# Rework of the second layer's softmax combine: when it is issued, which engine does each scaling, and how the output accumulator is evacuated

A Trainium2 kernel in Tile, reviewed for correctness before it was run.

## The reference

~~~python
import math
import jax, jax.numpy as jnp
from jax import lax
import numpy as np
D_MODEL = 1024
BATCH = 1
SEQ = 2048
DEPTH = 2
CHUNK = 64
HEAD_DIM = 64
ROPE_THETA = 10000.0
EPS = 1e-6
NEG_INF = -1e30
A_Q_HEADS = 8
A_KV_HEADS = 2
A_WINDOW = 128
A_WIN_CHUNKS = A_WINDOW // CHUNK
B_HEADS = 8
B_PREV_CHUNKS = 8
B_MAX_REL = 128
C_HEADS = 8
C_V_DIM = 2 * HEAD_DIM
Q_BLOCK = 128
A_Q = A_Q_HEADS * HEAD_DIM
A_KV = A_KV_HEADS * HEAD_DIM
A_W = A_Q
B_W = B_HEADS * HEAD_DIM
EVEN_IN = A_Q + 2 * A_KV + A_W + 4 * B_W
EVEN_MIX = A_W + B_W
C_QK = C_HEADS * 2 * HEAD_DIM
C_W = C_HEADS * C_V_DIM
ODD_IN = 2 * C_QK + 2 * C_W
N_EVEN = (DEPTH + 1) // 2
N_ODD = DEPTH // 2
EVEN_SIZES = (A_Q, A_KV, A_KV, A_W, B_W, B_W, B_W, B_W)
kernel_name = "chunk_causal_hybrid_swa_relbias_diffattn"
def rms_norm(x, g):
    xf = x.astype(jnp.float32)
    y = xf * lax.rsqrt(jnp.mean(xf * xf, axis=-1, keepdims=True) + EPS)
    return (y * g.astype(jnp.float32)).astype(x.dtype)
def rope_tables(seq):
    inv = 1.0 / (ROPE_THETA ** (jnp.arange(0, HEAD_DIM, 2, dtype=jnp.float32) / HEAD_DIM))
    ang = jnp.arange(seq, dtype=jnp.float32)[:, None] * inv[None, :]
    return jnp.cos(ang), jnp.sin(ang)
def apply_rope(x, cos, sin):
    x1, x2 = jnp.split(x.astype(jnp.float32), 2, axis=-1)
    c = cos[None, :, None, :]
    s = sin[None, :, None, :]
    return jnp.concatenate([x1 * c - x2 * s, x2 * c + x1 * s], axis=-1).astype(x.dtype)
def to_chunks(t):
    b, s = t.shape[0], t.shape[1]
    return t.reshape(b, s // CHUNK, CHUNK, *t.shape[2:])
def chunk_band(t, n_prev):
    nc = t.shape[1]
    tp = jnp.pad(t, ((0, 0), (n_prev, 0), (0, 0), (0, 0), (0, 0)))
    band = jnp.stack([tp[:, j:j + nc] for j in range(n_prev + 1)], axis=2)
    return band.reshape(t.shape[0], nc, (n_prev + 1) * CHUNK, *t.shape[3:])
def band_valid(nc, n_prev):
    c = jnp.arange(nc)[:, None]
    j = jnp.arange(n_prev + 1)[None, :]
    return jnp.repeat((c - n_prev + j) >= 0, CHUNK, axis=1)
def sliding_window_sink_attention(q, k, v, sinks):
    b, s = q.shape[0], q.shape[1]
    nc = s // CHUNK
    g = A_Q_HEADS // A_KV_HEADS
    qc = to_chunks(q).reshape(b, nc, CHUNK, A_KV_HEADS, g, HEAD_DIM)
    kb = chunk_band(to_chunks(k), A_WIN_CHUNKS)
    vb = chunk_band(to_chunks(v), A_WIN_CHUNKS)
    scores = jnp.einsum('bcqhgd,bclhd->bchgql', qc, kb).astype(jnp.float32) / math.sqrt(HEAD_DIM)
    valid = band_valid(nc, A_WIN_CHUNKS)[None, :, None, None, None, :]
    scores = jnp.where(valid, scores, NEG_INF)
    sink = sinks.astype(jnp.float32).reshape(A_KV_HEADS, g)[None, None, :, :, None, None]
    sink = jnp.broadcast_to(sink, scores.shape[:-1] + (1,))
    probs = jax.nn.softmax(jnp.concatenate([scores, sink], axis=-1), axis=-1)[..., :-1]
    out = jnp.einsum('bchgql,bclhd->bcqhgd', probs.astype(v.dtype), vb)
    return out.reshape(b, s, A_Q_HEADS * HEAD_DIM)
def chunked_relbias_attention(q, k, v, rel_table):
    b, s = q.shape[0], q.shape[1]
    nc = s // CHUNK
    band_len = (B_PREV_CHUNKS + 1) * CHUNK
    qc = to_chunks(q)
    kb = chunk_band(to_chunks(k), B_PREV_CHUNKS)
    vb = chunk_band(to_chunks(v), B_PREV_CHUNKS)
    scores = jnp.einsum('bcqhd,bclhd->bhcql', qc, kb).astype(jnp.float32) / math.sqrt(HEAD_DIM)
    qpos = B_PREV_CHUNKS * CHUNK + jnp.arange(CHUNK)
    kpos = jnp.arange(band_len)
    rel = jnp.clip(qpos[:, None] - kpos[None, :], -B_MAX_REL, B_MAX_REL) + B_MAX_REL
    bias = rel_table.astype(jnp.float32)[:, rel]
    scores = scores + bias[None, :, None, :, :]
    valid = band_valid(nc, B_PREV_CHUNKS)[None, None, :, None, :]
    probs = jax.nn.softmax(jnp.where(valid, scores, NEG_INF), axis=-1)
    out = jnp.einsum('bhcql,bclhd->bcqhd', probs.astype(v.dtype), vb)
    return out.reshape(b, s, B_HEADS * HEAD_DIM)
def differential_attention(q1, q2, k1, k2, v, lam):
    b, s = q1.shape[0], q1.shape[1]
    nb = s // Q_BLOCK
    scale = 1.0 / math.sqrt(HEAD_DIM)
    kchunk = jnp.arange(s) // CHUNK
    def block(i):
        start = i * Q_BLOCK
        qb1 = lax.dynamic_slice_in_dim(q1, start, Q_BLOCK, axis=1)
        qb2 = lax.dynamic_slice_in_dim(q2, start, Q_BLOCK, axis=1)
        qchunk = (start + jnp.arange(Q_BLOCK)) // CHUNK
        mask = (kchunk[None, :] <= qchunk[:, None])[None, None]
        s1 = jnp.einsum('bqhd,bkhd->bhqk', qb1, k1).astype(jnp.float32) * scale
        s2 = jnp.einsum('bqhd,bkhd->bhqk', qb2, k2).astype(jnp.float32) * scale
        p1 = jax.nn.softmax(jnp.where(mask, s1, NEG_INF), axis=-1)
        p2 = jax.nn.softmax(jnp.where(mask, s2, NEG_INF), axis=-1)
        a = p1 - lam * p2
        return jnp.einsum('bhqk,bkhd->bqhd', a.astype(v.dtype), v)
    out = lax.map(block, jnp.arange(nb))
    return jnp.transpose(out, (1, 0, 2, 3, 4)).reshape(b, s, C_HEADS, C_V_DIM)
def even_layer(x, norm_g, w_in, w_out, a_qn, a_kn, a_sinks, b_qn, b_kn, b_rel, cos, sin):
    b, s, _ = x.shape
    h = rms_norm(x, norm_g)
    proj = h @ w_in
    cuts = [int(c) for c in np.cumsum(EVEN_SIZES)[:-1]]
    aq, ak, av, ag, bq, bk, bv, bg = jnp.split(proj, cuts, axis=-1)
    aq = apply_rope(rms_norm(aq.reshape(b, s, A_Q_HEADS, HEAD_DIM), a_qn), cos, sin)
    ak = apply_rope(rms_norm(ak.reshape(b, s, A_KV_HEADS, HEAD_DIM), a_kn), cos, sin)
    av = av.reshape(b, s, A_KV_HEADS, HEAD_DIM)
    ya = sliding_window_sink_attention(aq, ak, av, a_sinks) * jax.nn.silu(ag)
    bq = rms_norm(bq.reshape(b, s, B_HEADS, HEAD_DIM), b_qn)
    bk = rms_norm(bk.reshape(b, s, B_HEADS, HEAD_DIM), b_kn)
    bv = bv.reshape(b, s, B_HEADS, HEAD_DIM)
    yb = chunked_relbias_attention(bq, bk, bv, b_rel) * jax.nn.silu(bg)
    y = jnp.concatenate([ya, yb], axis=-1) @ w_out
    return x + y
def odd_layer(x, norm_g, w_in, w_out, qn, kn, lq1, lk1, lq2, lk2, subln_g, cos, sin, lambda_init):
    b, s, _ = x.shape
    h = rms_norm(x, norm_g)
    proj = h @ w_in
    q, k, v, gate = jnp.split(proj, [C_QK, 2 * C_QK, 2 * C_QK + C_W], axis=-1)
    q = rms_norm(q.reshape(b, s, C_HEADS, 2, HEAD_DIM), qn)
    k = rms_norm(k.reshape(b, s, C_HEADS, 2, HEAD_DIM), kn)
    q1 = apply_rope(q[:, :, :, 0], cos, sin)
    q2 = apply_rope(q[:, :, :, 1], cos, sin)
    k1 = apply_rope(k[:, :, :, 0], cos, sin)
    k2 = apply_rope(k[:, :, :, 1], cos, sin)
    v = v.reshape(b, s, C_HEADS, C_V_DIM)
    lam = (jnp.exp(jnp.sum(lq1.astype(jnp.float32) * lk1.astype(jnp.float32)))
           - jnp.exp(jnp.sum(lq2.astype(jnp.float32) * lk2.astype(jnp.float32)))
           + lambda_init)
    o = differential_attention(q1, q2, k1, k2, v, lam)
    o = rms_norm(o, subln_g) * (1.0 - lambda_init)
    y = (o.reshape(b, s, C_W) * jax.nn.silu(gate)) @ w_out
    return x + y
def setup_inputs(seed: int = 0) -> dict:
    key = jax.random.key(seed)
    ks = jax.random.split(key, 24)
    f32 = jnp.float32
    def gain(k, shape):
        return jnp.ones(shape, f32) + 0.02 * jax.random.normal(k, shape, f32)
    return {
        "x": jax.random.normal(ks[0], (BATCH, SEQ, D_MODEL), f32),
        "ev_norm": gain(ks[1], (N_EVEN, D_MODEL)),
        "ev_w_in": jax.random.normal(ks[2], (N_EVEN, D_MODEL, EVEN_IN), f32) * D_MODEL ** -0.5,
        "ev_w_out": jax.random.normal(ks[3], (N_EVEN, EVEN_MIX, D_MODEL), f32) * EVEN_MIX ** -0.5,
        "ev_a_q_norm": gain(ks[4], (N_EVEN, HEAD_DIM)),
        "ev_a_k_norm": gain(ks[5], (N_EVEN, HEAD_DIM)),
        "ev_a_sinks": jax.random.normal(ks[6], (N_EVEN, A_Q_HEADS), f32),
        "ev_b_q_norm": gain(ks[7], (N_EVEN, HEAD_DIM)),
        "ev_b_k_norm": gain(ks[8], (N_EVEN, HEAD_DIM)),
        "ev_b_rel_bias": 0.5 * jax.random.normal(ks[9], (N_EVEN, B_HEADS, 2 * B_MAX_REL + 1), f32),
        "od_norm": gain(ks[10], (N_ODD, D_MODEL)),
        "od_w_in": jax.random.normal(ks[11], (N_ODD, D_MODEL, ODD_IN), f32) * D_MODEL ** -0.5,
        "od_w_out": jax.random.normal(ks[12], (N_ODD, C_W, D_MODEL), f32) * C_W ** -0.5,
        "od_q_norm": gain(ks[13], (N_ODD, HEAD_DIM)),
        "od_k_norm": gain(ks[14], (N_ODD, HEAD_DIM)),
        "od_lambda_q1": 0.1 * jax.random.normal(ks[15], (N_ODD, HEAD_DIM), f32),
        "od_lambda_k1": 0.1 * jax.random.normal(ks[16], (N_ODD, HEAD_DIM), f32),
        "od_lambda_q2": 0.1 * jax.random.normal(ks[17], (N_ODD, HEAD_DIM), f32),
        "od_lambda_k2": 0.1 * jax.random.normal(ks[18], (N_ODD, HEAD_DIM), f32),
        "od_subln": gain(ks[19], (N_ODD, C_V_DIM)),
    }
def reference(x, ev_norm, ev_w_in, ev_w_out, ev_a_q_norm, ev_a_k_norm, ev_a_sinks,
              ev_b_q_norm, ev_b_k_norm, ev_b_rel_bias, od_norm, od_w_in, od_w_out,
              od_q_norm, od_k_norm, od_lambda_q1, od_lambda_k1, od_lambda_q2,
              od_lambda_k2, od_subln):
    cos, sin = rope_tables(x.shape[1])
    for layer in range(DEPTH):
        i = layer // 2
        if layer % 2 == 0:
            x = even_layer(x, ev_norm[i], ev_w_in[i], ev_w_out[i], ev_a_q_norm[i],
                           ev_a_k_norm[i], ev_a_sinks[i], ev_b_q_norm[i], ev_b_k_norm[i],
                           ev_b_rel_bias[i], cos, sin)
        else:
            lambda_init = 0.8 - 0.6 * math.exp(-0.3 * layer)
            x = odd_layer(x, od_norm[i], od_w_in[i], od_w_out[i], od_q_norm[i], od_k_norm[i],
                          od_lambda_q1[i], od_lambda_k1[i], od_lambda_q2[i], od_lambda_k2[i],
                          od_subln[i], cos, sin, lambda_init)
    return x
_drawn_inputs = setup_inputs
def setup_inputs(seed=0):
    import zlib
    import numpy as np
    out = dict(_drawn_inputs(seed))
    spreads = {}
    factors = {'ev_norm': 8.0,
     'ev_a_q_norm': 8.0,
     'ev_a_k_norm': 8.0,
     'ev_a_sinks': 8.0,
     'ev_b_q_norm': 8.0,
     'ev_b_k_norm': 8.0,
     'ev_b_rel_bias': 2.875,
     'od_norm': 3.695,
     'od_q_norm': 7.012,
     'od_k_norm': 7.223,
     'od_lambda_q1': 2.692,
     'od_lambda_k1': 3.707,
     'od_lambda_q2': 2.876,
     'od_lambda_k2': 5.849,
     'od_subln': 8.0}
    for name, (base, spread) in spreads.items():
        noise = np.random.default_rng([zlib.crc32(name.encode()), seed]).standard_normal(out[name].shape)
        drawn = base * np.exp(spread * noise) if base else spread * noise
        out[name] = __import__('jax').numpy.asarray(drawn.astype(out[name].dtype))
    for name, factor in factors.items():
        out[name] = (out[name] * factor).astype(out[name].dtype)
    return out
~~~

## The kernel before

This version passed the check below.

Parts that the change does not touch are left out, as marked.

~~~python
import math
from itertools import islice
from contextlib import ExitStack, nullcontext
import concourse.bass as bass
import concourse.tile as tile
from concourse import mybir
from concourse.masks import make_identity
from concourse._compat import with_exitstack
F32 = mybir.dt.float32
F32R = mybir.dt.float32r
AF = mybir.ActivationFunctionType
ALU = mybir.AluOpType
AX = mybir.AxisListType
PSUM = bass.MemoryType.PSUM
DRAM = bass.MemoryType.DRAM
P = 128
S = 2048
D = 1024
KT = D // P
NTB = 4
BLK = NTB * P
NB = S // BLK
HD = 64
EPS = 1e-6
NEG = -1e30
LAMBDA_INIT = 0.8 - 0.6 * math.exp(-0.3 * 1)
def f32(ap):
    return ap.bitcast(F32)
def weave(*gens):
    live = [[g, 0, max(n, 1)] for g, n in gens]
    while live:
        st = min(live, key=lambda e: (e[1] + 1) / e[2])
        try:
# ... lines 34 to 37 left out
def pace(first, queue, side, lag, share):
    done, trailed, sided, cur, live = 0.0, 0.0, 0, None, True
    while live or cur or queue:
        if live and (done - trailed < lag() or not (cur or queue)):
            u = next(first, None)
            live = u is not None
            done += u or 0
        else:
            cur = cur or queue.pop(0)
            u = next(cur, None)
            if u is None:
                cur = None
            trailed += u or 0
        while sided < share((done + trailed) / 2) and next(side, None):
            sided += 1
    for _ in side:
        pass
def beside(*gens):
    live = list(gens)
    while live:
        went = 0
        for g in list(live):
            u = next(g, None)
            if u is None:
                live.remove(g)
            elif u:
                went = 1
                yield u
        if live and not went:
            yield 0
class Trunk:
    LATE = 8
    AHEAD = 2
    BANKS0, LAG0, SHARE0 = (3, 3, 1, 1), 9, 0.85
    FIN = 18
    BANKS1, LAG1 = (4, 2, 1, 1), (30, 30, 36, 36)
    STAGES1 = ((0, 0), (44, 84), (1088, 504))
    def __init__(self, ctx, tc, args, out):
        self.ctx, self.tc, self.nc = ctx, tc, tc.nc
        self.a, self.out = args, out
        self.scratch()
        self.constants()
    def scratch(self):
        dram = self.ctx.enter_context(self.tc.tile_pool(name="scr", bufs=1, space=DRAM))
        def d(name, shape):
            return dram.tile(shape, F32, tag=name, name=name)
        self.s0 = {
            "aqH": d("aqH", [4, P, S]), "aqL": d("aqL", [4, P, S]),
            "akH": d("akH", [1, P, S]), "akL": d("akL", [1, P, S]),
            "av": d("av", [S, 2 * 192]),
            "bqH": d("bqH", [4, P, S]), "bqL": d("bqL", [4, P, S]),
            "bkH": d("bkH", [4, P, S]), "bkL": d("bkL", [4, P, S]),
# ... lines 90 to 103 left out
    def constants(self):
        nc, a = self.nc, self.a
        c = self.ctx.enter_context(self.tc.tile_pool(name="const", bufs=1))
        nc.scalar.preload_act_table_set("natural_log_exp_and_others")
        def t(name, shape, dt=F32):
            return c.tile(shape, dt, tag=name, name=name)
# ... lines 110 to 115 left out
        self.ones = t("ones", [P, P], F32R)
        nc.scalar.activation(self.ones, self.ident, AF.Copy, bias=1.0, scale=0.0)
        self.small = [t(*x) for x in (
            ("ev_a_q_norm", [P, HD]), ("ev_a_k_norm", [P, HD]), ("od_q_norm", [P, HD]), ("od_k_norm", [P, HD]),
            ("bq_g", [P, 1]), ("bk_g", [P, 1]), ("b_gain", [P, 1]), ("sink", [P, 8]), ("nsink", [P, 8]),
            ("nlam", [P, 1]), ("sub", [P, 1]),
        )]
    def parameters(self, tmp):
        nc, a = self.nc, self.a
        lv, lp = (tmp[:, i * HD:(i + m) * HD].rearrange("p (m d) -> p m d", d=HD) for i, m in ((0, 4), (4, 2)))
        ls = tmp[:, 6 * HD:6 * HD + 4]
        *norms, gq, gk, self.b_gain, self.sink, self.nsink, self.nlam, self.sub = self.small
        self.gain = {}
        for n, g in zip(("ev_a_q_norm", "ev_a_k_norm", "od_q_norm", "od_k_norm"), norms):
# ... lines 130 to 141 left out
        nc.scalar.activation(ls[:, 2:4], ls[:, 0:2], AF.Exp)
        nc.vector.scalar_tensor_tensor(self.nlam, ls[:, 3:4], -LAMBDA_INIT, ls[:, 2:3], ALU.add, ALU.subtract)
        nc.sync.dma_start(self.sub, a["od_subln"].rearrange("o d -> d o"))
        nc.vector.tensor_scalar(self.sub, self.sub, 1.0 - LAMBDA_INIT, None, ALU.mult)
    def rope_tables(self, pool, gain, scale, tag):
        nc = self.nc
        C = pool.tile([P, S // P, HD], F32, tag=tag + "C", name=tag + "C")
        Sn = pool.tile([P, S // P, HD], F32, tag=tag + "S", name=tag + "S")
# ... lines 150 to 155 left out
        v.tensor_tensor(Sn[:, :, 32:64], self.sin, g(0), ALU.mult)
        if scale != 1.0:
            v.tensor_scalar(C, C, scale, None, ALU.mult)
        v.tensor_scalar(Sn[:, :, 0:32], Sn[:, :, 0:32], -scale, None, ALU.mult)
        if scale != 1.0:
            v.tensor_scalar(Sn[:, :, 32:64], Sn[:, :, 32:64], scale, None, ALU.mult)
        return C, Sn
    def rstd(self, pool, ss, n, scale, tag):
        nc = self.nc
        def t(s):
            return pool.tile([P, n], F32, tag=tag + s, name=tag + s)
        ln, y0, ms, u, r = t("ln"), t("y0"), t("ms"), t("u"), t("r")
        nc.scalar.activation(ln, ss, AF.Ln, bias=self.eps, scale=scale)
        nc.scalar.activation(y0, ln, AF.Exp, scale=-0.5)
        nc.vector.tensor_scalar(ms, ss, scale, EPS, ALU.mult, ALU.add)
        nc.vector.scalar_tensor_tensor(u, y0, -0.5, y0, ALU.mult, ALU.mult)
        nc.vector.tensor_tensor(u, u, ms, ALU.mult)
        nc.vector.scalar_tensor_tensor(r, u, 1.5, y0, ALU.add, ALU.mult)
        return r
    def mm3(self, ps, aH, aL, bH, bL, first, last, after=None):
        mm = self.nc.tensor.matmul
        with self.tc.issue_after(after) if after is not None else nullcontext():
            mm(ps, aH, bH, start=first, stop=False)
            mm(ps, aH, bL, start=False, stop=False)
            mm(ps, aL, bH, start=False, stop=last)
    def project(self, layer):
        with ExitStack() as es:
            self._project(es, layer)
    def _project(self, es, layer):
        nc, tc, a = self.nc, self.tc, self.a
        x = a["x"] if layer == 0 else self.x1
        W = a["ev_w_in"] if layer == 0 else a["od_w_in"]
        s = self.s0 if layer == 0 else self.s1
        n = f"p{layer}"
        pool = lambda nm, bufs, **kw: es.enter_context(tc.tile_pool(name=n + nm, bufs=bufs, **kw))
# ... lines 191 to 202 left out
        def hidden_tile(part, i):
            pl, tag = (self.big, "w") if layer == 0 else (self.hv, "h") if i else (ev, "v")
            return pl.tile([P, KT, BLK], F32R, tag=tag, name=n + "h" + part)
        def weight_tiles():
            i = chunks[0] % 12 if layer == 0 else None
            chunks[0] += 1
            for part in "HL":
                if layer == 1:
                    yield wp.tile([P, 512], F32R, tag="w", name=n + "w" + part)
                elif i < 8:
                    yield self.yp.tile([P, 512], F32R, tag="y" + part, name=n + "w" + part)
                else:
                    yield self.yt.tile([P, 512], F32R, tag="yt", name=n + "w" + part)
        g_in = xp.tile([P, D], F32, tag="g_in", name=n + "g_in", bufs=1)
        nc.sync.dma_start(g_in, a["ev_norm" if layer == 0 else "od_norm"].to_broadcast([P, D]))
        tabs = {}
        def tables():
            if layer == 0:
                self.parameters(xp.tile([P, D], F32, tag="xt", name=n + "tmp"))
            self.cos = xp.tile([P, S // P, 32], F32, tag="xt", name=n + "cos")
            self.sin = xp.tile([P, S // P, 32], F32, tag="xt", name=n + "sin")
# ... lines 224 to 249 left out
        def weights_by(c0, width, W, wH, wL, first=False):
            for kh in range(4):
                ws = st.tile([P, 2, 512], F32, tag="ws", name=n + "ws")
# ... lines 253 to 256 left out
                for k in range(2):
                    h, l = weight_tiles()
                    nc.scalar.activation(h[:, :width], ws[:, k, :width], AF.Copy)
                    low = nc.vector if first and k else nc.gpsimd
                    low.tensor_tensor(l[:, :width], ws[:, k, :width], f32(h[:, :width]), ALU.subtract)
                    wH.append(h)
                    wL.append(l)
                yield
        def hidden(b, i, between=()):
            hH, hL = hidden_tile("H", i), hidden_tile("L", i)
            between = iter(between)
            for j in range(NTB):
                t = b * NTB + j
                xt = xp.tile([P, D], F32, tag="xt", name=n + "xt")
                nc.sync.dma_start(xt, x[t * P:(t + 1) * P, :])
                junk = xp.tile([P, D], F32, tag="vb", name=n + "junk", bufs=2 - layer)
                ss = sm.tile([P, 1], F32, tag="xss", name=n + "xss")
# ... lines 274 to 276 left out
                for q in range(2):
                    ps = ptr.tile([P, 512], F32, tag="tr", name=n + "trh")
# ... lines 279 to 283 left out
                    oL = hL[:, q * 4:q * 4 + 4, j * P:(j + 1) * P]
                    nc.scalar.activation(oH, ps3, AF.Copy)
                    nc.vector.tensor_tensor(oL, ps3, f32(oH), ALU.subtract)
                next(between, None)
            for _ in between:
                pass
            if layer == 1 and b:
                tok = slice(b * BLK, (b + 1) * BLK)
                nc.sync.dma_start(s["hH"][:, :, tok].rearrange("k p t -> p k t"), f32(hH))
                nc.sync.dma_start(s["hL"][:, :, tok].rearrange("k p t -> p k t"), f32(hL))
            return hH, hL
        def project_tile(h, j, w, width):
            ps = pmm.tile([P, 512], F32, tag="mm", name=n + "mm")
# ... lines 297 to 302 left out
        def normed(ps, nh, tab, t):
            wd = nh * HD
            v3 = lambda ap: ap.rearrange("p (h d) -> p h d", d=HD)
            sq = sb.tile([P, 512], F32, tag="sq", name=n + "sq")
            ss = sm.tile([P, 8], F32, tag="qss", name=n + "qss")
# ... lines 308 to 310 left out
            xn = sb.tile([P, 512], F32, tag="xn", name=n + "xn", bufs=5)
            xv = v3(xn[:, :wd])
            nc.vector.tensor_tensor(xv, v3(ps[:, :wd]), r.unsqueeze(2).to_broadcast([P, nh, HD]), ALU.mult)
            if tab is None:
                return xn
            C, Sn = tabs[tab]
            t2 = sb.tile([P, 512], F32, tag="t2", name=n + "t2")
            tv = v3(t2[:, :wd])
            for o in (0, 32):
# ... lines 320 to 322 left out
                )
            nc.gpsimd.tensor_tensor(xv, xv, C[:, t, :].unsqueeze(1).to_broadcast([P, nh, HD]), ALU.mult)
            nc.gpsimd.tensor_tensor(xn[:, :wd], xn[:, :wd], t2[:, :wd], ALU.add)
            return xn
        def pairs_out(xs, npair, b, o):
            for p in range(npair):
                ps = ptr.tile([P, 512], F32, tag="tr", name=n + "trq")
                for j in range(NTB):
                    nc.tensor.transpose(ps[:, j * P:(j + 1) * P], xs[j][:, p * P:(p + 1) * P], self.ident)
                eH = sb.tile([P, 512], F32R, tag="eH", name=n + "eH", bufs=3)
                eL = sb.tile([P, 512], F32R, tag="eL", name=n + "eL", bufs=3)
                g = self.b_gain
                if not o.get("gain"):
                    nc.scalar.activation(eH, ps, AF.Copy)
                    nc.vector.tensor_tensor(eL, ps, f32(eH), ALU.subtract)
                else:
                    nc.scalar.activation(eH, ps, AF.Copy, scale=g)
                    nc.vector.scalar_tensor_tensor(eL, ps, g, f32(eH), ALU.mult, ALU.subtract)
                nc.sync.dma_start(s[o["dH"]][o["p0"] + p, :, b * BLK:(b + 1) * BLK], f32(eH))
# ... lines 342 to 360 left out
        for half in range(2):
            blocks = (NB - 1 - 2 * half, NB - 2 - 2 * half)
            ready = None
            if half == 0 and layer == 0:
                ready = [], []
                by = weights_by(groups[0][1], groups[0][2], W, *ready, first=True)
                next(by)
                h = [hidden(blocks[0], 0, by)]
            else:
                h = [hidden(blocks[0], 0)]
            if not tabs:
                tables()
            h.append(hidden(blocks[1], 1))
            self.last_hidden = h[1]
            for gi, (kind, c0, width, o) in enumerate(groups):
                w = ready or weights(c0, width)
                ready = None
                if gi >= self.AHEAD:
                    next(ahead, None)
                for bi, b in enumerate(blocks):
                    if kind == "gate":
                        for c in range(4):
                            if half == 1 and gi == len(groups) - 1 and bi * 4 + c >= 8 - self.LATE:
                                self.late.append((b, c, w, h[bi], o["r0"]))
                                continue
                            ps = pmm.tile([P, 512], F32, tag="mm", name=n + "mg")
# ... lines 387 to 391 left out
                            gt = self.yp.tile([P, 512], F32, tag="xr", name=n + "gt", bufs=2)
# ... lines 393 to 401 left out
                    for j in range(NTB):
# ... lines 403 to 407 left out
                        elif kind == "akv":
                            xs.append(normed(ps, 2, o["tab"], t))
                            vt = sb.tile([P, 2, 192], F32R, tag="sq", name=n + "vt")
# ... lines 411 to 415 left out
                        elif kind == "bv":
                            vt = xp.tile([P, 4, 4, HD], F32R, tag="vb", name=n + "vb", bufs=2 - layer)
# ... lines 418 to 421 left out
                        else:
                            vt = gp.tile([P, 512], F32, tag="v", name=n + "v", bufs=3)
# ... lines 424 to 427 left out
    def out_tile(self, y, w, j, t, c, xin, xout, sb, pmm, n, tag, xtag="xr", xbufs=None, order=range(KT), after=None):
        nc = self.nc
        tok, cs = slice(t * P, (t + 1) * P), slice(c * 512, (c + 1) * 512)
        xr = sb.tile([P, 512], F32, tag=xtag, name=n + "xr", bufs=xbufs)
        nc.sync.dma_start(xr, xin[tok, cs])
        ps = pmm.tile([P, 512], F32, tag=tag, name=n + "om")
# ... lines 434 to 444 left out
    def layer0(self, steps=("project", "mix")):
        pool = self.tc.tile_pool
# ... lines 447 to 455 left out
    def _mix0(self, es):
        nc, tc, a, s = self.nc, self.tc, self.a, self.s0
        n = "m"
        pool = lambda nm, bufs, **kw: es.enter_context(tc.tile_pool(name=n + nm, bufs=bufs, **kw))
# ... lines 460 to 463 left out
        NS, NTR, NO, NM = self.BANKS0
# ... lines 465 to 469 left out
        def small(tag, m=1):
            return sm.tile([P, m], F32, tag=tag, name=n + tag)
        def load_q(H, L, h, b, res):
# ... lines 473 to 475 left out
            qd = ld.tile([P, BLK], F32R, tag="qd", name=n + "qd", bufs=3)
            nc.sync.dma_start(f32(qd[0:HD, :]), s[H][h // 2, r, tok])
            nc.sync.dma_start(f32(qd[HD:P, :]), s[H][h // 2, r, tok])
            ql = ld.tile([P, BLK], F32R, tag="ql", name=n + "ql", bufs=3)
# ... lines 480 to 487 left out
        edge = ld.tile([P, 384], F32, tag="edge", name=n + "edge", bufs=1)
        far = ld.tile([P, 8], F32, tag="far", name=n + "far", bufs=1)
# ... lines 490 to 494 left out
        def load_group(b, g):
            k0, k1 = max(0, b * BLK - P), (b + 1) * BLK
            ks = ld.tile([P, 640], F32R, tag="ksA", name=n + "ksA", bufs=1)
            load_k(ks, "akH", "akL", 0, g, k0, k1)
            vt = ld.tile([P, 5, 192], F32R, tag="vA", name=n + "vA", bufs=1)
# ... lines 500 to 509 left out
        def split_pt(ps, wd, tag):
            H = sb.tile([P, 512], F32R, tag="ptH", name=n + "ptH", bufs=3)
            L = sb.tile([P, 512], F32R, tag="ptL", name=n + "ptL", bufs=3)
            nc.scalar.activation(H[:, :wd], ps[:, :wd], AF.Copy)
            nc.vector.tensor_tensor(L[:, :wd], ps[:, :wd], f32(H[:, :wd]), ALU.subtract)
            return H, L
        def join(yt, O, e):
            hi = slice(e * HD, (e + 1) * HD)
            lo = slice((1 - e) * HD, (2 - e) * HD)
            tmp = sb.tile([P, BLK], F32, tag="low", name=n + "low", bufs=1)
            nc.scalar.activation(tmp[hi, :], O[lo, :], AF.Copy)
            nc.vector.tensor_tensor(yt[hi, :], O[hi, :], tmp[hi, :], ALU.add)
        def finish(yt, row, b):
            gt = ld.tile([P, BLK], F32, tag="gt", name=n + "gt", bufs=1)
            nc.sync.dma_start(gt, s["g"][row:row + P, b * BLK:(b + 1) * BLK])
            nc.gpsimd.tensor_tensor(yt, yt, gt, ALU.mult)
            return yt
        def split_y(yt):
            yH = yp.tile([P, BLK], F32R, tag="yH", name=n + "yH")
            yL = yp.tile([P, BLK], F32R, tag="yL", name=n + "yL")
            nc.scalar.activation(yH, yt, AF.Copy)
            nc.gpsimd.tensor_tensor(yL, yt, f32(yH), ALU.subtract)
            return yH, yL
        def scores_a(h, b, res):
# ... lines 534 to 537 left out
            ks, vt, k0 = group[g]
            nm, l, es_, r = small("anm", 4), small("al", 4), small("aes", 4), small("ar", 4)
            pt = sb.tile([P, NTB, 256], F32, tag="PA", name=n + "PA")
            for z in range(2):
                zs = slice(2 * z, 2 * z + 2)
                ps = pS.tile([P, 2, 256], F32, tag="S", name=n + "SA")
                for i in range(2):
# ... lines 545 to 547 left out
                    score(ps[:, i, lo:256], res["q"], j, ks, c0 + lo, c0 + 256)
                if b == 0 and z == 0:
                    nc.vector.memset(ps[:, 0, 0:P], NEG)
                nc.vector.memset(ps[0:HD, :, 192:256], NEG)
# ... lines 552 to 563 left out
            for j in range(NTB):
                nc.gpsimd.tensor_scalar(pt[:, j, :], pt[:, j, :], r[:, j:j + 1], 1.0, ALU.mult, ALU.mult)
            res.update(p=pt, v=vt, k0=k0)
            yield 0.5
        def values_a(h, b, yt, ys, res):
            pt, vt, k0 = res["p"], res["v"], res["k0"]
            e = h % 2
            O = pO.tile([P, BLK], F32, tag="O", name=n + "OA")
# ... lines 572 to 585 left out
            for bank in banks:
                tp = ptr.tile([P, 512], F32, tag="tr", name=n + "trA")
# ... lines 588 to 593 left out
                H, L = split_pt(tp, end, "A")
# ... lines 595 to 605 left out
        def scores_b(h, b, res):
            k0, k1 = max(0, (b - 1) * BLK), (b + 1) * BLK
            load_q("bqH", "bqL", h, b, res)
            ks = load_k(ld.tile([P, 1024], F32R, tag="ks", name=n + "ks"), "bkH", "bkL", h // 2, h % 2, k0, k1)
            vt = ld.tile([P, 8, P], F32R, tag="v", name=n + "vB")
# ... lines 611 to 614 left out
            bias = ld.tile([P, 256], F32, tag="bias", name=n + "bias")
            nc.sync.dma_start(bias, a["relb"][h])
            nc.gpsimd.tensor_scalar(bias, bias, 1.0, far[:, h:h + 1], ALU.mult, ALU.add)
            nc.gpsimd.memset(bias[0:HD, 192:256], NEG)
            probs = res["p"] = []
            res.update(v=vt, k0=k0)
            for j in range(NTB):
# ... lines 622 to 625 left out
                pb = sb.tile([P, 640], F32, tag="PB", name=n + "PB", bufs=8)
                cuts = [(w0, 384), (384, 640)] if w0 < 384 else [(w0, 640)]
                m, nm, l, r = small("bm", 2), small("bnm"), small("bl"), small("br")
                for z, (ca, cz) in enumerate(cuts):
                    ps = pS.tile([P, 512], F32, tag="S", name=n + "SB")[:, :cz - ca]
# ... lines 631 to 639 left out
                nc.vector.reciprocal(r, l)
                nc.gpsimd.tensor_scalar(pb[:, w0:640], pb[:, w0:640], r, 1.0, ALU.mult, ALU.mult)
                probs.append(pb)
                yield 7 / 8
        def values_b(h, b, yt, ys, res):
            e = h % 2
            probs, vt, k0 = res["p"], res["v"], res["k0"]
            O = pO.tile([P, BLK], F32, tag="O", name=n + "OB")
            kts = [k for k in (0, -1, -2, -3, -4, 1, 2, 3) if b * NTB + k >= 0]
            for i, kt in enumerate(kts):
                j0, j1 = max(0, kt), min(NTB - 1, kt + 4) + 1
                wd = (j1 - j0) * P
                tp = ptr.tile([P, 512], F32, tag="tr", name=n + "trB")
# ... lines 653 to 655 left out
                H, L = split_pt(tp, wd, "B")
# ... lines 657 to 667 left out
        def projected(b):
            for k in ended:
                if k not in split[b]:
                    split[b][k] = split_y(done[b][k])
                    yield 1
            def follow(i):
                k = ended[i]
                if k in done[b - 1] and len(split[b - 1]) == i:
                    split[b - 1][k] = split_y(done[b - 1][k])
            for j, c in units:
                while next_load(c):
                    pass
                pm, tag = (pO, "O") if b == 0 and j % 2 else (pmm, "om")
                after = follow if b and (j, c) == units[-1] else None
                yield from self.out_tile(
                    split[b], w, j, b * NTB + j, c, a["x"], self.x1, yp, pm, n, tag, xbufs=2, order=ended, after=after
                )
        def late_gate(b, c, wg, h, r0):
            cs = slice(c * P, (c + 1) * P)
            ps = pmm.tile([P, BLK], F32, tag="om", name=n + "lg")
# ... lines 688 to 692 left out
            sg = sb.tile([P, BLK], F32, tag="sg", name=n + "sg", bufs=1)
            gt = yp.tile([P, BLK], F32, tag="xr", name=n + "gt", bufs=2)
            nc.scalar.activation(gt, ps, AF.Copy)
            nc.scalar.activation(sg, gt, AF.Exp, scale=-1.0)
            nc.scalar.activation(sg, sg, AF.Ln, bias=self.one)
            nc.scalar.activation(sg, sg, AF.Exp, scale=-1.0)
            nc.gpsimd.tensor_tensor(gt, gt, sg, ALU.mult)
            nc.sync.dma_start(s["g"][r0 + c * P:r0 + (c + 1) * P, b * BLK:(b + 1) * BLK], gt)
            yield 1
        loads = []
        def load_w(c):
            for i in range(2):
                t = self.big.tile([P, KT, BLK], F32R, tag="w", name=n + "w")
# ... lines 706 to 708 left out
        def next_load(upto=1):
            if loads and loads[0][0] <= upto:
                _, dst, src = loads.pop(0)
                nc.sync.dma_start(f32(dst), src)
# ... lines 713 to 715 left out
        def heads():
            for b in reversed(range(NB)):
                for i in range(16):
                    p, e, is_b = i // 4, i % 2, (i // 2) % 2
                    h = 2 * p + e
                    if e == 0:
                        while b < NB - 1 and len(split[b + 1]) < min(8, i // 2 - 1):
                            next(side)
                        yt = self.yt.tile([P, BLK], F32, tag="yt", name=n + "yt")
# ... lines 725 to 728 left out
        def outs():
# ... lines 730 to 736 left out
            for b in reversed(range(1, NB)):
                while len(done[b]) < 8:
                    yield 0
                yield from projected(b)
# ... lines 741 to 744 left out
    def layer1(self, steps=("project", "mix")):
        pool = self.tc.tile_pool
        with pool(name="hv", bufs=2) as self.hv:
            if "project" in steps:
                self.project(1)
            if "mix" in steps:
                self.mix1()
    def mix1(self):
        with ExitStack() as es:
            self._mix1(es)
    def _mix1(self, es):
        nc, tc, a, s = self.nc, self.tc, self.a, self.s1
        n = "c"
        pool = lambda nm, bufs, **kw: es.enter_context(tc.tile_pool(name=n + nm, bufs=bufs, **kw))
# ... lines 759 to 766 left out
        NS, NTR, NO, NM = self.BANKS1
# ... lines 768 to 772 left out
        def small(tag, m=1):
            return sm.tile([P, m], F32, tag=tag, name=n + tag)
        def load_q(h, b):
            tok = slice(b * BLK, (b + 1) * BLK)
            qd = ld.tile([P, 2, BLK], F32R, tag="qd", name=n + "qd")
            ql = ld.tile([P, 2, BLK], F32R, tag="ql", name=n + "ql")
# ... lines 779 to 784 left out
        def scores(h, b, q, K, res, then):
            qd, ql = q
            us = res["u"] = []
            for j in range(NTB):
                t = b * NTB + j
                nk = (t + 1) * P
                cuts = [(c, min(nk, c + 512)) for c in range(0, nk, 512)]
                nb = len(cuts)
                js = slice(j * P, (j + 1) * P)
                nm = small("nm", 8).rearrange("p (m z) -> p m z", m=2)
                el = small("el", 16).rearrange("p (m z i) -> p m z i", m=2, i=2)
                e, la = el[:, :, :, 0], el[:, :, :, 1]
                l, rl = small("l", 2), small("rl", 2)
                rows = []
                for m in range(2):
                    chunks = []
                    for z, (c, ce) in enumerate(cuts):
                        wd = ce - c
                        ps = pS.tile([P, 512], F32, tag="S", name=n + "S")[:, :wd]
                        kt = K[z, m]
                        mm(ps, qd[:, m, js], kt[:, :wd], start=True, stop=False)
                        self.anchor = mm(ps, ql[:, m, js], kt[:, :wd], start=False, stop=True).ins
                        if ce == nk:
                            nc.vector.memset(ps[0:HD, wd - 64:], NEG)
                        nc.vector.tensor_reduce(nm[:, m, z:z + 1], ps, AX.X, ALU.max, negate=True)
                        chunks.append((sb if m else pp).tile([P, 512], F32, tag=f"P{m}", name=n + f"P{m}", bufs=8 if m else None))
                        acc = la[:, m, z:z + 1] if nb > 1 else l[:, m:m + 1]
                        exp = nc.scalar.activation(chunks[z][:, :wd], ps, AF.Exp, bias=nm[:, m, z:z + 1], accum_out=acc).ins
                        while parts:
                            parts.pop(0)(exp)
                        then(j, m, z)
                        yield wd / 256
                    rows.append(chunks)
                if nb > 1:
                    top, pe = small("top", 2), small("pe", 8).rearrange("p (m z) -> p m z", m=2)[:, :, :nb]
                    nc.vector.tensor_reduce(top, nm[:, :, :nb], AX.X, ALU.min)
                    for m in range(2):
                        nc.scalar.activation(e[:, m, :nb], nm[:, m, :nb], AF.Exp, bias=top[:, m:m + 1], scale=-1.0)
                    nc.vector.tensor_reduce(pe, el[:, :, :nb, :], AX.X, ALU.mult)
                    nc.vector.tensor_reduce(l, pe, AX.X, ALU.add)
                nc.vector.reciprocal(rl, l)
                nc.vector.tensor_scalar(rl[:, 1:2], rl[:, 1:2], self.nlam, None, ALU.mult)
                parts.append(lambda exp, r=(rows, cuts, e, rl): combine(exp, *r))
                us.append(rows[0])
        parts = []
        def combine(exp, rows, cuts, e, rl):
            nb = len(cuts)
            for z, (c, ce) in enumerate(cuts):
                p1, p2 = (rows[m][z][:, :ce - c] for m in range(2))
                e1, c2 = 1.0, rl[:, 1:2]
                if nb > 1:
                    e1, c2 = e[:, 0, z:z + 1], small("c2")
                    nc.vector.tensor_scalar(c2, e[:, 1, z:z + 1], rl[:, 1:2], None, ALU.mult)
                with tc.issue_after(exp) if exp is not None else nullcontext():
                    nc.scalar.activation(p2, p2, AF.Copy, scale=c2)
                nc.gpsimd.tensor_scalar(p1, p1, rl[:, 0:1], e1, ALU.mult, ALU.mult)
                nc.gpsimd.tensor_tensor(p1, p1, p2, ALU.add)
        def values(h, b, res):
            us = res["u"]
            O = pO.tile([P, BLK], F32, tag="O", name=n + "O")
            nkt = (b + 1) * NTB
            for kt in range(nkt):
                j0 = max(0, kt - b * NTB)
                wd = (NTB - j0) * P
                tp = ptr.tile([P, 512], F32, tag="tr", name=n + "tr")
                kk = (kt % 4) * P
                for j in range(j0, NTB):
                    nc.tensor.transpose(tp[:, (j - j0) * P:(j - j0 + 1) * P], us[j][kt // 4][:, kk:kk + P], self.ident)
                T = sb.tile([P, 512], F32, tag="pt", name=n + "pt", bufs=6)
                nc.vector.tensor_copy(T[:, :wd], tp[:, :wd])
                v = res["v"][kt // 4][:, kk:kk + P]
                mm(O[:, j0 * P:], v, T[:, :wd], start=(kt == 0), stop=(kt == nkt - 1), skip_group_check=True)
                if kt == 2:
                    while normal:
                        normal.pop(0)()
                if kt == min(6, nkt - 1):
                    while stores:
                        stores.pop(0)()
                yield wd / P
            gate(h, b, O)
        normal, stores, y = [], [], {b: {} for b in range(NB)}
        def gate(h, b, O):
            rows, tok = slice(h * P, (h + 1) * P), slice(b * BLK, (b + 1) * BLK)
            g = sb.tile([P, BLK], F32, tag="g", name=n + "gg")
            nc.sync.dma_start(g, s["g"][rows, tok])
            o = ot.tile([P, BLK], F32, tag="ot", name=n + "ot")
            nc.scalar.activation(o, O, AF.Copy)
            sq = sb.tile([P, BLK], F32, tag="sq", name=n + "sq", bufs=1)
            nc.scalar.activation(sq, o, AF.Square)
            sg = sb.tile([P, BLK], F32, tag="sg", name=n + "sg", bufs=1)
            nc.scalar.activation(sg, g, AF.Exp, scale=-1.0)
            nc.scalar.activation(sg, sg, AF.Ln, bias=self.one)
            nc.gpsimd.tensor_tensor(o, o, g, ALU.mult)
            def rest():
                ms = ptr.tile([P, BLK], F32, tag="tr", name=n + "ms")
                mm(ms, f32(self.ones), sq, start=True, stop=True)
                nc.scalar.activation(sq, ms, AF.Ln, bias=self.eps, scale=1.0 / P)
                nc.vector.scalar_tensor_tensor(sg, sq, 0.5, sg, ALU.mult, ALU.add)
                nc.scalar.activation(sg, sg, AF.Exp, scale=-1.0)
                nc.vector.scalar_tensor_tensor(o, o, self.sub, sg, ALU.mult, ALU.mult)
                if b == 0 or (h, b) in place:
                    split(h, b, o)
                    ended.add((h, b))
                else:
                    stores.append(store)
            def store():
                with tc.issue_after(self.loaded):
                    nc.sync.dma_start(s["o"][rows, tok], o)
                ended.add((h, b))
            normal.append(rest)
        def y_tiles(h, b):
            if (h, b) not in place:
                return [yp.tile([P, BLK], F32R, tag="y", name=n + "y") for _ in range(2)]
            pl, tags = place[h, b]
            return [pl.tile([P, BLK], F32R, tag=t, name=n + "y" + t, bufs=3 if pl is ld else None) for t in tags]
        def split(h, b, o):
            yH, yL = y_tiles(h, b)
            nc.scalar.activation(yH, o, AF.Copy)
            nc.gpsimd.tensor_tensor(yL, o, f32(yH), ALU.subtract)
            y[b][h] = yH, yL
        def fetch(h, b):
            if (h, b) in ended and h not in y[b]:
                o = ot.tile([P, BLK], F32, tag="ot", name=n + "oy")
                nc.sync.dma_start(o, s["o"][h * P:(h + 1) * P, b * BLK:(b + 1) * BLK])
                split(h, b, o)
        def load_k(h, i, m):
            tok = slice(i * BLK, (i + 1) * BLK)
            k = kp.tile([P, BLK], F32R, tag=f"k{m}", name=n + f"k{m}")
# ... lines 913 to 916 left out
        def load_v(h, i):
            tok = slice(i * BLK, (i + 1) * BLK)
            v = vp.tile([P, BLK], F32, tag="v", name=n + "v")
# ... lines 920 to 929 left out
        def gates():
            for b in range(NB):
                tok = slice(b * BLK, (b + 1) * BLK)
                for c in range(8):
                    ps = pG.tile([P, BLK], F32, tag="G", name=n + "G")
                    for k in range(KT):
                        if k % 4 == 0:
                            w = []
                            for part in "HL":
                                t = ld.tile([P, 4, P], F32R, tag="w" + part, name=n + "w" + part, bufs=3)
# ... lines 940 to 942 left out
                        self.mm3(ps, w[0][:, k % 4, :], w[1][:, k % 4, :], hH, hL, k == 0, k == KT - 1, self.anchor)
                        if c == 7 and b < NB - 1:
                            after = slice((b + 1) * BLK, (b + 2) * BLK)
                            nc.sync.dma_start(f32(hH), s["hH"][k, :, after])
# ... lines 947 to 950 left out
                    gt = ot.tile([P, BLK], F32, tag="ot", name=n + "gt")
                    nc.scalar.activation(gt, ps, AF.Copy)
                    nc.sync.dma_start(s["g"][c * P:(c + 1) * P, tok], gt)
                    yield 1
        def out_begin(b, j, c):
            rows, cols = slice((b * NTB + j) * P, (b * NTB + j + 1) * P), slice(c * 512, (c + 1) * 512)
            xr = ot.tile([P, BLK], F32, tag="ot", name=n + "xr")
            nc.sync.dma_start(xr, self.x1[rows, cols])
            pl, tag = (pG, "G") if b < NB - 1 else (pS, "S")
            return xr, pl.tile([P, 512], F32, tag=tag, name=n + "om"), self.out[rows, cols]
# ... lines 961 to 967 left out
        def projected(b):
            halves = (1, 0) if b % 2 else (0, 1)
            w = [(room[0][:, k, :], room[1][:, k, :]) for k in range(KT)]
            for i, c in enumerate(halves):
                for j in range(NTB):
                    xr, ps, to = out_begin(b, j, c)
                    for k in range(KT):
                        out_step(b, j, k, ps, w)
                        if j == NTB - 1 and i == 0:
                            load_w(halves[1], k, w[k])
                        elif j == NTB - 1:
# ... lines 979 to 982 left out
        def projected_last():
# ... lines 984 to 987 left out
            for pl, tag in tags[0]:
                t = pl.tile([P, 2, BLK], F32R, tag=tag, name=n + "w" + tag)
                pairs.append((t[:, 0, :], t[:, 1, :]))
            for i in range(4):
                pairs.append([
                    pl.tile([P, BLK], F32R, tag=tag, name=n + "w" + tag, bufs=8 if tag == "P1" else None)
# ... lines 994 to 997 left out
            for c, w in ((1, w[0]), (0, pairs)):
                tiles = [out_begin(b, j, c) for j in range(NTB)]
                for k in range(KT):
                    while (k, b) not in ended:
                        yield 0
                    for j in range(NTB):
# ... lines 1004 to 1009 left out
        def heads():
# ... lines 1011 to 1013 left out
            V = {}
            for (h, b), nxt in zip(order, order[1:] + [None]):
                at[0] = b
                after, spare = [None, {}], NB - keys(b)
                new = nxt and nxt[0] != h
                if nxt and not new:
                    after[1] = K
                def then(j, m, z):
                    if (j, m, z) == (2, 0, 0) and nxt:
                        after[0] = load_q(*nxt)
                    if (j, z) == (1, 0) and new:
                        for i in range(min(spare, keys(nxt[1]))):
                            after[1][i, m] = load_k(nxt[0], i, m)
                    if j == NTB - 1:
                        if new and z + spare < keys(nxt[1]):
                            after[1][z + spare, m] = load_k(nxt[0], z + spare, m)
                        if m == 0 and z not in V:
                            V[z] = load_v(h, z)
                res = {}
                yield from scores(h, b, q, K, res, then)
                res["v"] = [V[z] for z in range(b + 1)]
                if new:
                    V = {}
                queue.append(values(h, b, res))
                q, K = after
            while parts:
                parts.pop(0)(None)
            queue.append(leave())
        def leave():
            for waiting in normal, stores:
                while waiting:
                    waiting.pop(0)()
            yield 1
        def side():
            yield from gates()
            for b in range(NB):
                for h in range(8):
                    while (h, b) not in ended and b < NB - 1:
                        yield 0
                    fetch(h, b)
# ... lines 1054 to 1080 left out
def kernel(**inputs):
# ... lines 1082 to 1085 left out
    for name, v in _layout(inputs).items():
        arrays[f"in_{name}_dram"] = v
        args[name] = nc.dram_tensor(f"in_{name}_dram", v.shape, mybir.dt.from_np(v.dtype), kind="ExternalInput").ap()
    out = nc.dram_tensor("out_0_dram", (S, D), F32, kind="ExternalOutput").ap()
    with tile.TileContext(nc, schedule_with_timeline_sim=True) as tc:
        hybrid_trunk(tc, args, out)
    r = run_bass_kernel_spmd(nc, [arrays], core_ids=[0])
    return r.results[0]["out_0_dram"].reshape(1, S, D)
~~~

## The change

The change takes load off ScalarE and VectorE in the differential attention mix. The combine of a query tile is issued one exponential later, so it does not get in the way of the next tile's first chunk. The per-chunk factors for the second map come from one GpSimd instruction with `nlam` folded in, and every sixth scaling of the second map moves from ScalarE to GpSimd. The copy of `O` out of PSUM moves from ScalarE to VectorE.

~~~diff
--- before.py
+++ after.py
@@ -70,8 +70,9 @@
     AHEAD = 2
     BANKS0, LAG0, SHARE0 = (3, 3, 1, 1), 9, 0.85
     FIN = 18
     BANKS1, LAG1 = (4, 2, 1, 1), (30, 30, 36, 36)
+    SHARE2 = 6
     STAGES1 = ((0, 0), (44, 84), (1088, 504))
     def __init__(self, ctx, tc, args, out):
         self.ctx, self.tc, self.nc = ctx, tc, tc.nc
         self.a, self.out = args, out
@@ -809,9 +810,9 @@
                         nc.vector.tensor_reduce(nm[:, m, z:z + 1], ps, AX.X, ALU.max, negate=True)
                         chunks.append((sb if m else pp).tile([P, 512], F32, tag=f"P{m}", name=n + f"P{m}", bufs=8 if m else None))
                         acc = la[:, m, z:z + 1] if nb > 1 else l[:, m:m + 1]
                         exp = nc.scalar.activation(chunks[z][:, :wd], ps, AF.Exp, bias=nm[:, m, z:z + 1], accum_out=acc).ins
-                        while parts:
+                        while parts and (z or m):
                             parts.pop(0)(exp)
                         then(j, m, z)
                         yield wd / 256
                     rows.append(chunks)
@@ -822,24 +823,31 @@
                         nc.scalar.activation(e[:, m, :nb], nm[:, m, :nb], AF.Exp, bias=top[:, m:m + 1], scale=-1.0)
                     nc.vector.tensor_reduce(pe, el[:, :, :nb, :], AX.X, ALU.mult)
                     nc.vector.tensor_reduce(l, pe, AX.X, ALU.add)
                 nc.vector.reciprocal(rl, l)
-                nc.vector.tensor_scalar(rl[:, 1:2], rl[:, 1:2], self.nlam, None, ALU.mult)
+                if nb == 1:
+                    nc.vector.tensor_scalar(rl[:, 1:2], rl[:, 1:2], self.nlam, None, ALU.mult)
                 parts.append(lambda exp, r=(rows, cuts, e, rl): combine(exp, *r))
                 us.append(rows[0])
         parts = []
         def combine(exp, rows, cuts, e, rl):
             nb = len(cuts)
+            if nb > 1:
+                c2 = small("c2", 4)
+                nc.gpsimd.tensor_scalar(c2[:, :nb], e[:, 1, :nb], rl[:, 1:2], self.nlam, ALU.mult, ALU.mult)
             for z, (c, ce) in enumerate(cuts):
                 p1, p2 = (rows[m][z][:, :ce - c] for m in range(2))
-                e1, c2 = 1.0, rl[:, 1:2]
-                if nb > 1:
-                    e1, c2 = e[:, 0, z:z + 1], small("c2")
-                    nc.vector.tensor_scalar(c2, e[:, 1, z:z + 1], rl[:, 1:2], None, ALU.mult)
-                with tc.issue_after(exp) if exp is not None else nullcontext():
-                    nc.scalar.activation(p2, p2, AF.Copy, scale=c2)
+                e1 = e[:, 0, z:z + 1] if nb > 1 else 1.0
+                f2 = c2[:, z:z + 1] if nb > 1 else rl[:, 1:2]
                 nc.gpsimd.tensor_scalar(p1, p1, rl[:, 0:1], e1, ALU.mult, ALU.mult)
+                count[0] += 1
+                if count[0] % self.SHARE2:
+                    with tc.issue_after(exp) if exp is not None else nullcontext():
+                        nc.scalar.activation(p2, p2, AF.Copy, scale=f2)
+                else:
+                    nc.gpsimd.tensor_scalar(p2, p2, f2, 1.0, ALU.mult, ALU.mult)
                 nc.gpsimd.tensor_tensor(p1, p1, p2, ALU.add)
+        count = [0]
         def values(h, b, res):
             us = res["u"]
             O = pO.tile([P, BLK], F32, tag="O", name=n + "O")
             nkt = (b + 1) * NTB
@@ -867,9 +875,9 @@
             rows, tok = slice(h * P, (h + 1) * P), slice(b * BLK, (b + 1) * BLK)
             g = sb.tile([P, BLK], F32, tag="g", name=n + "gg")
             nc.sync.dma_start(g, s["g"][rows, tok])
             o = ot.tile([P, BLK], F32, tag="ot", name=n + "ot")
-            nc.scalar.activation(o, O, AF.Copy)
+            nc.vector.tensor_copy(o, O)
             sq = sb.tile([P, BLK], F32, tag="sq", name=n + "sq", bufs=1)
             nc.scalar.activation(sq, o, AF.Square)
             sg = sb.tile([P, BLK], F32, tag="sg", name=n + "sg", bufs=1)
             nc.scalar.activation(sg, g, AF.Exp, scale=-1.0)
~~~

## The check

The check is the build for the chip, then a run in the instruction-level simulator with its race detector on. The run must end, and the outputs must be finite and agree with the reference within bounds. The ways it can end:

A. it passes
B. a data race: two accesses to the same memory (SBUF, PSUM or DRAM) that nothing orders, a PSUM bank conflict among them
C. a semaphore race: a wait that different increments can meet, or an increment or clear that is not ordered with a wait and can change what the wait sees
D. deadlock or hang: instructions wait on each other for ever, whether the build finds the cycle, the simulator stops, or the run times out
E. NaN or inf turns up in an output or on the way
F. wrong values: finite, but they differ from the reference by more than the check allows
G. a read of memory that was never written or still holds another tile's data, or an access out of bounds
H. the build refuses the kernel: no space, an operand or instruction that the hardware rules do not allow, or a check of the builder such as low-precision accumulation
I. the chip stops the program with an error

## The review, before the run

**Least trusted: `while parts and (z or m):`.** Tile orders accesses by the order in which the code emits them. A combine must therefore be emitted before the transposes in `values` that read its result.

`parts` gets one entry per query tile. The entry for j = 3 is still pending when `scores(h, b)` ends. `heads` then runs `queue.append(values(h, b, res))` and enters the next `scores` without yielding.

Before the change, the next tile's first exponential popped that entry ahead of `yield wd / 256`, so `pace` could never start `values` too early. Now the first exponential has z = 0 and m = 0. Nothing is popped, and control returns to `pace` with the combine of j = 3 not emitted.

Whether `pace` then runs `values` depends on `done - trailed < lag()`:
- Scores yield 2·nk/256 = t + 1 units per tile, so 16b + 10 per (h, b): 10, 26, 42, 58.
- `values` yields the same totals.
- The lag is at most 36, from `BANKS1, LAG1 = (4, 2, 1, 1), (30, 30, 36, 36)`. The call is in omitted lines, but `at[0] = b` points to indexing by block.

For b = 3, the previous values are used up when the scores are about 36 units in. The queue is then empty, so `not (cur or queue)` runs the scores to the end. At the next yield the difference is 58 plus up to 2, which is not below 36, and `values(h, 3)` starts.

Its first step, kt = 0, transposes `us[j][kt // 4]` for every j, 3 included. With a difference of 60 and lag 36, seven steps run (kt 0 to 6) before the scores resume and the combine is emitted.

These steps read the raw exponentials of map 1. Each chunk is relative to its own maximum, with no `rl`, no `e`, and no subtracted second map. The later combine rewrites p1 in place, too late for the matmuls already emitted.

b = 2 fails the same way, since 42 is above 36. b = 1 escapes: 26 + 2 = 28 < 30. b = 0 escapes with a wide margin. The very last head also escapes, because `while parts: parts.pop(0)(None)` drains before control returns.

The error is large. With q and k gains near 7 the softmax is sharp, so a chunk that should weigh almost nothing enters with peak weight 1. The last 128 rows of blocks 2 and 3 are wrong for nearly every head. The RMS norm cannot repair a wrong direction.

**No tool error from this.** The chunks are fully written by their exponentials and still own their slots, so the early transposes are legal reads. Tile orders the later combine behind them as a write after read. Values stay finite.

**Slots.** The old order already needed 16 P0 chunks of b = 3 plus one of the next head before any value step. At the delayed exponential, seven value steps have freed chunk 0 of j = 0..2, so about 15 are needed. P1 has `bufs=8`, and at most the previous tile's 4 are waiting. No cycle through `issue_after(exp)` follows.

**Factors.** `c2[:, :nb]` from `e[:, 1, :nb]` has matching shapes, with nb ≤ 4. The product e·rl·nlam equals the old one. For nb = 1, `rl[:, 1:2]` is still multiplied by `nlam`, and `c2` is never touched. Two pointer scalars on GpSimd were already used for p1.

**GpSimd share.** p1 and p2 are SBUF tiles, so the rule in the Trainium skill's "PSUM — Partial Sum Buffer" that GpSimd cannot reach PSUM is kept. `count` is set before any combine runs.

**Evacuation.** `nc.vector.tensor_copy(o, O)` is an fp32 PSUM to SBUF copy. Tile orders it after the last matmul and before the bank is reused.

**Space.** `c2` grows from 4 to 16 bytes per partition, inside the 32-byte padding.

Chances: A 4%, B 1%, C 0.5%, D 2%, E 0.5%, F 90%, G 1%, H 0.5%, I 0.5%.

Forecast: F

## The result

The version gave wrong values.

~~~text
output 0 (1, 2048, 1024): relative error 7.148e-02 (under 2e-2 is asked for); farthest at (0, 1925, 313): 2.7761192321777344 for 53.123207092285156
~~~

## Why

**The fault.** The line `while parts and (z or m):` leaves the combine of a head block's last query tile unemitted when control first returns to `pace`. The reader of that result, `values`, is already in the queue by then.

`parts` holds one entry per query tile. Entries for j = 0, 1, 2 are popped at the second exponential of the next tile of the same block, before `heads` queues `values(h, b, res)`. The entry for j = 3 is still pending when `scores(h, b)` ends. `heads` runs `queue.append(values(h, b, res))` and enters the next `scores` with no yield between.

In the old code the first exponential there popped the entry ahead of `yield wd / 256`. In the new code that exponential has z = 0 and m = 0, so nothing is popped and the yield comes first.

**Why `pace` takes the opening.** A tile t yields t + 1 units of scores, so block b yields 16b + 10, which is 42 for b = 2 and 58 for b = 3. `values` yields the same total and cannot be started before it is queued. At that first yield the backlog is therefore at least 42 or 58, plus 0.5 to 2 for the new chunk.

No entry of `BANKS1, LAG1 = (4, 2, 1, 1), (30, 30, 36, 36)` exceeds 36. The test `done - trailed < lag()` fails and `values` runs. With 60 units of backlog and a lag of 36, seven steps of 4 units are emitted before scores resume.

Those steps transpose `us[j][kt // 4]` for j = 3 before its combine exists in the program. They take map 1's raw exponentials: each relative to its own chunk maximum, without `rl`, without `e`, without the second map. The combine then rewrites `p1` in place, ordered behind those reads. Every access is ordered and every byte is written, so only the values are wrong.

**Tie to the message.** Row 1925 lies in block 3 (rows 1536 to 2047), at offset 389, which is tile j = 3 (rows 1920 to 2047). The farthest error falls in the tile the account predicts.

**Repair.** None is shown. The smallest, not run, is `while parts and (z or m or j == 0):`. The j = 3 entry is then emitted at the next block's first exponential, before the yield, as in the passing version. The delay between tiles of one block is kept.

This would cure the fault: the combine precedes the transposes in code order, so Tile orders the transposes after it. Draining `parts` before `queue.append(values(h, b, res))` would do the same, also not run.

The factors in `c2`, the `SHARE2` split, the swapped order inside `combine` and `nc.vector.tensor_copy(o, O)` play no part in this account.

**Not settled.** The call that supplies `lag` and the head order are in omitted lines, so it is inferred that `lag` comes from `LAG1`, and the exact number of early steps is not fixed. The check names one element only. The extent of wrong rows, the error in block 2 and the figure 7.148e-02 are not derived.

## On a chip

The fault would do the same harm on a chip: the built program itself places the transposes before the combine, with semaphores that enforce that order, so the chip would compute the same wrong rows without any error. This rests on the code and on Tile ordering accesses as the code emits them; no chip run is shown.

## The review in hindsight

The review was right, in letter and in cause. The deciding step was to ask what has been emitted at the moment `pace` regains control: "Nothing is popped, and control returns to `pace` with the combine of j = 3 not emitted." It then showed with the unit counts that `pace` would use the opening, since 58 and 42 exceed every lag in `LAG1`. It also saw that early reads of fully written tiles raise no tool error, which separated F from B and G. The reported row, in tile j = 3 of block 3, fits.

One statement went past its evidence: "The last 128 rows of blocks 2 and 3 are wrong for nearly every head." The result names a single element of block 3. The count of seven steps likewise assumes a lag of 36 and a first chunk of 512 columns; the review did say that the lag call is in omitted lines.

## What to carry to other kernels

Where generators interleave emission and the framework orders accesses by code order, moving a producer past a `yield` can move it past its consumer. For each deferred action, check that it is emitted before any yield at which its reader may already be queued, above all for the last item of one group and the first of the next.
Work out the scheduler's backlog with real numbers to see whether it takes the opening. An early read of a written tile that is later updated in place is ordered and legal, so a race detector or a check for unwritten memory need not report it; look for it in the emission order and compare values against a reference.
